# A change to a kernel

A Trainium2 kernel in Tile. Each change is traced through the code before it is run; then its result is given, and at the end why.

## The inputs

From the reference program:

~~~python
D_MODEL = 1024
BATCH = 1
SEQ = 512
DEPTH = 2
D_FF = 2816
NORM_EPS = 1e-6
FFN_RES_WEIGHT = 0.5
D_CONV = D_MODEL
CONV_WIDTH = 31
CONV_LN_EPS = 1e-5
MLA_HEADS = 8
Q_LORA = 512
KV_LORA = 256
QK_NOPE = 128
QK_ROPE = 64
V_HEAD = 128
ROPE_THETA = 10000.0
Q_BLOCK = 128
IN_COLS = 2 * D_CONV + Q_LORA + KV_LORA + QK_ROPE
OUT_COLS = D_CONV + MLA_HEADS * V_HEAD
RWKV_HEAD = 64
RWKV_HEADS = D_MODEL // RWKV_HEAD
DECAY_LORA = 64
AAA_LORA = 64
GATE_LORA = 128
RWKV_GN_EPS = 64e-5
N_SHIFT_MIX = 6
kernel_name = 'hybrid_conv_mla_rwkv7_macaron'
~~~

The reference program's inputs, by name, type and shape:

~~~text
x: float32 [1, 512, 1024]
positions: int32 [1, 512]
ffn_norm: float32 [2, 2, 1024]
ffn_w_gate: float32 [2, 2, 1024, 2816]
ffn_w_up: float32 [2, 2, 1024, 2816]
ffn_w_down: float32 [2, 2, 2816, 1024]
mix_norm_even: float32 [1, 1024]
w_in: float32 [1, 1024, 2880]
conv_w: float32 [1, 31, 1024]
conv_b: float32 [1, 1024]
conv_ln_g: float32 [1, 1024]
conv_ln_b: float32 [1, 1024]
q_norm: float32 [1, 512]
w_uq: float32 [1, 512, 1536]
kv_norm: float32 [1, 256]
w_ukv: float32 [1, 256, 2048]
w_out: float32 [1, 2048, 1024]
mix_norm_odd: float32 [1, 1024]
time_mu: float32 [1, 6, 1024]
w_r: float32 [1, 1024, 1024]
w_k: float32 [1, 1024, 1024]
w_v: float32 [1, 1024, 1024]
w_o: float32 [1, 1024, 1024]
w0: float32 [1, 1024]
w1: float32 [1, 1024, 64]
w2: float32 [1, 64, 1024]
a0: float32 [1, 1024]
a1: float32 [1, 1024, 64]
a2: float32 [1, 64, 1024]
g1: float32 [1, 1024, 128]
g2: float32 [1, 128, 1024]
k_k: float32 [1, 1024]
k_a: float32 [1, 1024]
r_k: float32 [1, 16, 64]
ln_x_g: float32 [1, 1024]
ln_x_b: float32 [1, 1024]
final_norm: float32 [1024]
~~~

## The kernel

This version passes the check below. Parts that the changes do not touch are left out, as marked.

~~~python
from contextlib import ExitStack, contextmanager
from itertools import zip_longest
import numpy as np
import concourse.bass as bass
import concourse.tile as tile
from concourse import mybir
from concourse.masks import make_identity
F32 = mybir.dt.float32
F32R = mybir.dt.float32r
I32 = mybir.dt.int32
AF = mybir.ActivationFunctionType
ALU = mybir.AluOpType
AX = mybir.AxisListType
P = 128
T = 512
D = 1024
KD = D // P
DFF = 2816
NJ = DFF // P
NORM_EPS = 1e-6
C = 64
NC = T // C
RAW, UNIT = 8, 4
PE_CONV = 4
CONV_STEPS = 1, 2, 5, 5, 5, 6, 6, 6, 6, 7
FIRST = 2
MIX_GROUPS = 1, 1, 1, 1, 1, 3
RWKV_GROUPS = 4, 4
PROJ_GROUPS = {"w_k": (2, 2, 2, 2), "w_r": (2, 2, 2, 2), "w_v": (2, 2, 2, 2)}
DECAY = float(np.exp(-0.5))
ROWS = slice(0, 64), slice(64, P)
class Weights:
    def __init__(self, k, src, nblocks, name):
        self.k, self.src, self.n, self.name = k, src, nblocks, name
        self.q = self.loaded = 0
        self.raws, self.raw, self.hi, self.lo = [], None, None, None
    def load(self):
        k, q = self.k, self.loaded
        u, c, m = q // 16, q % 16, min(RAW, self.n - q)
        raw = k.wpool.tile([P, RAW * P], F32, tag="raw", name=f"{self.name}r{q}", bufs=k.nraw)
        k.nc.sync.dma_start(out=raw[:, : m * P], in_=self.src[u, :, c * P : (c + m) * P])
        self.raws.append(raw)
        self.loaded += m
    def next(self, n=1):
        k, nc, q = self.k, self.k.nc, self.q
        if q % RAW == 0:
            if self.loaded == q:
                self.load()
            self.raw = self.raws.pop(0)
        if q % UNIT == 0:
            m = min(UNIT, self.n - q)
            part = self.raw[:, (q % RAW) * P : (q % RAW + m) * P]
            self.hi = k.wpool.tile([P, UNIT * P], F32R, tag="whi", name=f"{self.name}h{q}", bufs=k.nsplit)
            self.lo = k.wpool.tile([P, UNIT * P], F32R, tag="wlo", name=f"{self.name}l{q}", bufs=k.nsplit)
            nc.scalar.copy(out=self.hi[:, : m * P], in_=part)
            nc.vector.tensor_sub(self.lo[:, : m * P], part, self.hi[:, : m * P].bitcast(F32))
        self.q += n
        s = slice((q % UNIT) * P, (q % UNIT + n) * P)
        return self.hi[:, s], self.lo[:, s]
class Trunk:
    def __init__(self, tc, ctx, vecs):
        self.tc, self.nc = tc, tc.nc
        nc = self.nc
        self.cpool = ctx.enter_context(tc.tile_pool(name="consts", bufs=1))
        self.dram = ctx.enter_context(tc.tile_pool(name="scratch", bufs=1, space=bass.MemoryType.DRAM))
        self.vecs, self.vec = vecs, {}
        self.load_vectors(self.cpool, "norms")
        self.ident = self.cpool.tile([P, P], F32, name="ident")
        make_identity(nc, self.ident)
        self.ones = self.cpool.tile([P, P], F32, name="ones")
        nc.gpsimd.memset(self.ones, 1.0)
        self.mhalf = self.cpool.tile([P, 8], F32, name="mhalf")
        nc.scalar.activation(out=self.mhalf, in_=self.ones[:, 0:8], func=AF.Copy, scale=-0.5)
        self.rest_mu = self.cpool.tile([P, 6 * KD], F32, name="rest_mu")
        nc.vector.tensor_scalar(out=self.rest_mu, in0=self.col("time_mu", 0, 6 * KD), scalar1=-1.0, scalar2=1.0, op0=ALU.mult, op1=ALU.add)
        self.x = [self.cpool.tile([P, T], F32, name=f"x{f}") for f in range(KD)]
        self.n = 0
        self.nraw, self.nsplit = 3, 4
        self.wpool = ctx.enter_context(tc.tile_pool(name="weights", bufs=1))
        self.xpool = ctx.enter_context(tc.tile_pool(name="operands", bufs=1))
    @contextmanager
    def phase(self, name, bufs, banks):
        self.bufs = bufs
        with self.tc.tile_pool(name=name, bufs=1, reuse_waits="tile") as self.apool:
            with self.psum_banks(name, banks):
                yield
    @contextmanager
    def psum_banks(self, name, banks):
        self.banks = banks
        with self.tc.tile_pool(name=name + "_ps", bufs=1, space=bass.MemoryType.PSUM, reuse_waits="tile") as self.ps:
            yield
    def tile(self, name, tag="t", dt=F32, n=T):
        self.n += 1
        if tag == "xs":
            return self.xpool.tile([P, n], dt, tag=tag, name=f"{name}_{self.n}", bufs=16)
        return self.apool.tile([P, n], dt, tag=tag, name=f"{name}_{self.n}", bufs=self.bufs[tag])
    def small(self, name, n=4, dt=F32):
        self.n += 1
        return self.apool.tile([P, n], dt, tag=f"s{n}", name=f"{name}_{self.n}", bufs=self.bufs.get(f"s{n}", 8))
    def psum(self, name, tag="ps"):
        self.n += 1
        return self.ps.tile([P, T], F32, tag=tag, name=f"{name}_{self.n}", bufs=self.banks[tag])
    def col(self, name, k=0, n=1):
        part, c, _ = COLS[name]
        return self.vec[part][:, c + k : c + k + n]
    def load_vectors(self, pool, part):
        cols = PARTS[part]
        t = pool.tile([P, cols.stop - cols.start], F32, tag="vec", name="vec_" + part, bufs=1)
        self.nc.sync.dma_start(out=t, in_=self.vecs[:, cols])
        self.vec[part] = t
    def product(self, out, w, x, start, stop):
        nc = self.nc
        (wh, wl), (xh, xl) = w, x
        nc.tensor.matmul(out, lhsT=wh, rhs=xh, start=start, stop=False)
        nc.tensor.matmul(out, lhsT=wh, rhs=xl, start=False, stop=False)
        nc.tensor.matmul(out, lhsT=wl, rhs=xh, start=False, stop=stop)
    def split(self, src, name, tag):
        hi, lo = self.tile(name + "h", tag, F32R), self.tile(name + "l", tag, F32R)
        self.nc.scalar.copy(out=hi, in_=src)
        self.nc.vector.tensor_sub(lo, src, hi.bitcast(F32))
        return hi, lo
    def sum_squares(self, tiles, tag="t"):
        nc = self.nc
        sqs = []
        for x in tiles:
            sq = self.tile("sq", tag)
            nc.scalar.activation(out=sq, in_=x, func=AF.Square)
            if len(sqs) == 2:
                nc.vector.tensor_add(sqs[0], sqs[0], sqs.pop())
            sqs.append(sq)
        return sqs
    def token_mean(self, addends, count, tag="pt", eps=0.0):
        nc = self.nc
        ps = self.psum("tf", tag)
        for i, a in enumerate(addends):
            for b in range(4):
                nc.tensor.matmul(ps[:, b : b + 1], lhsT=a[:, b * P : (b + 1) * P], rhs=self.ones[:, 0:1],
                                 start=i + b == 0, stop=(i == len(addends) - 1), skip_group_check=True)
        m = self.small("tm")
        nc.vector.tensor_scalar(out=m, in0=ps[:, 0:4], scalar1=1.0 / count, scalar2=eps, op0=ALU.mult, op1=ALU.add)
        return m
    def inv_root(self, m, r=None):
        r = self.small("ir") if r is None else r
        self.nc.gpsimd.tensor_tensor(out=r, in0=m, in1=self.mhalf[:, 0:4], op=ALU.pow)
        return r
    def spread_psum(self, r, tag="t", bank="pt"):
        nc = self.nc
        dg = self.tile("dg", tag)
        for b in range(4):
            nc.vector.tensor_scalar_mul(dg[:, b * P : (b + 1) * P], self.ident, r[:, b : b + 1])
        ps = self.psum("bc", bank)
        nc.tensor.matmul(ps, lhsT=self.ones, rhs=dg, start=True, stop=True)
        return ps
    def await_norm(self, gain, last=False):
        self.n += 1
        self.gain, self.last, self.xs = gain, last, []
        self.squares = [self.cpool.tile([P, T], F32, tag="r", name=f"r{self.n}", bufs=2)]
    def finished(self, f):
        nc = self.nc
        g = self.col(self.gain, f)
        sq = self.tile("sq") if f else self.squares[0]
        if self.last:
            self.xs.append(self.tile("xg", "xs"))
        else:
            self.xs.append((self.tile("xh", "xs", F32R), self.tile("xl", "xs", F32R)))
# ... lines 166 to 175 left out
    def norm_column(self):
        rcol = self.cpool.tile([P, 4], F32, tag="rcol", name=f"rcol{self.n}", bufs=2)
        return self.inv_root(self.token_mean(self.squares, D, eps=NORM_EPS), rcol)
    def norm(self):
        rcol = self.norm_column()
        self.nc.vector.tensor_copy(self.squares[0], self.spread_psum(rcol))
        return self.squares[0], rcol
    def ffn(self, name, w_gu, w_down, coming, x=None, out=None):
        with self.phase(name, {"h": 2 * NJ, "t": 10}, {"ps": 6, "pt": 2}):
            gu = Weights(self, w_gu, 2 * NJ * KD, name + "gu")
            if x is not None:
                for f in range(KD):
                    self.nc.sync.dma_start(out=self.x[f], in_=x[:, f, :])
                    if f in (0, 2, 4):
                        gu.load()
                    self.finished(f)
            self.ffn_body(name, gu, w_down, coming, out)
    def dense_group(self, n, w, xs, tag="ps"):
        out = [self.psum("grp", tag) for _ in range(n)]
        for k, x in enumerate(xs):
            for ps in out:
                self.product(ps, w.next(), x, k == 0, k == len(xs) - 1)
        return out
    def ffn_body(self, name, gu, w_down, coming, out):
        nc = self.nc
        xs = self.xs
        dn = Weights(self, w_down, NJ * KD, name + "dn")
        first = self.dense_group(2 * FIRST, gu, xs)
        r, _ = self.norm()
        hs = []
        for j in range(NJ):
# ... lines 207 to 212 left out
            t = self.tile("t")
            nc.vector.tensor_mul(t, ps[0], r)
            s = self.tile("s")
            nc.scalar.activation(out=s, in_=t, func=AF.Silu)
            h = self.tile("h")
            nc.vector.tensor_mul(h, s, ps[1])
            hs.append(self.split(h, "h", "h"))
        self.await_norm(*coming)
        for f in range(KD):
            p = self.psum("d")
            self.dense(p, dn, hs)
            t = self.tile("t")
            nc.vector.scalar_tensor_tensor(out=t, in0=p, scalar=0.5, in1=r, op0=ALU.mult, op1=ALU.mult)
            nc.vector.tensor_add(self.x[f], self.x[f], t)
            self.finished(f)
            if self.last and f == 5:
                half = self.turned(0)
        if self.last:
            self.final(out, half)
    def rope_tables(self, pos):
        nc = self.nc
        pi = self.tile("pos", dt=I32)
        nc.sync.dma_start(out=pi, in_=pos.partition_broadcast(P))
        a, n, c = self.tile("ang"), self.tile("turn"), self.tile("red")
        self.cos, self.sin = self.tile("cos", "a"), self.tile("sin", "a")
        nc.vector.tensor_copy(a, pi)
        nc.vector.tensor_scalar_mul(a, a, self.col("inv_freq"))
        magic = 1.5 * 2.0**23
        nc.vector.tensor_scalar(out=n, in0=a, scalar1=1 / (2 * np.pi), scalar2=magic, op0=ALU.mult, op1=ALU.add)
        nc.vector.tensor_scalar_add(n, n, -magic)
        c1 = 6.28125
        c2 = float(np.float32(np.floor((2 * np.pi - c1) * 2**20) / 2**20))
        for part in (c1, c2, 2 * np.pi - c1 - c2):
            nc.vector.scalar_tensor_tensor(out=a, in0=n, scalar=-part, in1=a, op0=ALU.mult, op1=ALU.add)
        nc.vector.tensor_scalar(out=a, in0=a, scalar1=3.1415925, scalar2=-3.1415925, op0=ALU.min, op1=ALU.max)
        nc.vector.scalar_tensor_tensor(out=c, in0=a, scalar=-1.0, in1=a, op0=ALU.mult, op1=ALU.max)
        nc.scalar.activation(out=self.sin, in_=a, func=AF.Sin, scale=self.col("sign"))
        nc.scalar.activation(out=self.cos, in_=c, func=AF.Sin, scale=-1.0, bias=self.col("half_pi"))
    def rope(self, src, out):
        nc = self.nc
        sw, t = self.tile("sw"), self.tile("rt")
        nc.scalar.copy(out=sw[0:64, :], in_=src[64:128, :])
        nc.scalar.copy(out=sw[64:128, :], in_=src[0:64, :])
        nc.vector.tensor_mul(t, src, self.cos)
        nc.vector.tensor_mul(sw, sw, self.sin)
        nc.vector.tensor_add(out, t, sw)
    def latent(self, zs, gain, r, rcol):
        nc = self.nc
        m = self.token_mean(self.sum_squares(zs, "ln"), len(zs) * P, "pt")
        v, f = self.small("lv"), self.small("lf")
        nc.vector.tensor_mul(v, m, rcol)
        nc.vector.tensor_mul(v, v, rcol)
        nc.vector.tensor_scalar_add(v, v, NORM_EPS)
        nc.vector.tensor_mul(f, self.inv_root(v), rcol)
        rho = self.tile("rho", "ln")
        nc.vector.tensor_copy(rho, self.spread_psum(f, "ln", "pt"))
        out = []
        for k, z in enumerate(zs):
            nc.vector.scalar_tensor_tensor(out=z, in0=z, scalar=self.col(gain, k), in1=rho, op0=ALU.mult, op1=ALU.mult)
            out.append(self.split(z, "lat", "a"))
        return out
    def dense(self, out, w, xs):
        for i, x in enumerate(xs):
            self.product(out, w.next(), x, i == 0, i == len(xs) - 1)
    def mixer(self, pos, *args):
        with self.phase("mixer", {"a": 34, "cv": KD - PE_CONV, "ct": PE_CONV, "p": 10, "t": 5, "ln": 3, "s1": 12, f"s{3 * PE_CONV}": 1}, {"ps": 3, "sc": 2, "pt": 2, "wo": 1}):
            self.load_vectors(self.apool, "mixer")
            self.rope_tables(pos)
            self.conv_pad()
            self.causal_mask()
            self.mixer_body(*args)
    def causal_mask(self):
        nc = self.nc
        self.mask = self.apool.tile([P, T], F32, tag="mask", name="mask", bufs=1)
        nc.gpsimd.memset(self.mask, 0.0)
        nc.gpsimd.affine_select(out=self.mask[:, T - P :], in_=self.mask[:, T - P :], pattern=[[-1, P]],
                                compare_op=ALU.is_ge, fill=-1e30, base=0, channel_multiplier=1)
    def conv_pad(self):
        self.hd = self.dram.tile([PE_CONV, P, T + 3], F32, name="hd")
        z = self.small("pad", 3 * PE_CONV)
        self.nc.gpsimd.memset(z, 0.0)
        self.nc.sync.dma_start(out=self.hd[:, :, 0:3].rearrange("c p t -> p c t"), in_=z.rearrange("p (c t) -> p c t", t=3))
    def tap_weights(self, c):
        ws = []
        for g in range(2):
            d = self.tile("cd", "a").rearrange("p (m i) -> p m i", i=32)
            self.nc.vector.tensor_mul(d, self.col("conv_t", 32 * c + 16 * g, 16).unsqueeze(2).to_broadcast([P, 16, 32]),
                                      self.col("diag", 0, 32).unsqueeze(1).to_broadcast([P, 16, 32]))
            ws += [d[:, m] for m in range(16)]
        return ws
    def conv_taps(self, c, ws):
        nc = self.nc
        xs = []
        for g in range(4):
            src = self.hd[c, 32 * g : 32 * g + 32]
            xs.append(self.tile("cx", "xs"))
            self.nc.sync.dma_start(out=xs[g], in_=bass.AP(src.tensor, src.offset, [[1, 4], [T + 3, 32], [1, T]]))
        ps = self.psum("cv", "pt")
        for m in range(8):
            for g in range(4):
                nc.tensor.matmul(ps[32 * g : 32 * g + 32, 4 * m :], lhsT=ws[8 * g + m], rhs=xs[g][:, : T - 4 * m],
                                 start=m == 0, stop=m == 7, skip_group_check=True)
        out = self.tile("cv", "ct")
        nc.scalar.activation(out=out, in_=ps, func=AF.Identity, bias=self.col("conv_b", c))
        return out
    def mixer_body(self, w_in, w_uq, w_uk, w_uv, w_out_attn, w_out_conv, coming):
        nc = self.nc
        scale = (128 + 64) ** -0.5
        xs = self.xs
        w = Weights(self, w_in, 23 * KD, "win")
        z = []
        first = self.dense_group(3, w, xs)
        r, rcol = self.norm()
        for i in range(6):
            if i < 3:
                ps = first[i]
            else:
                ps = self.psum("lat")
                self.dense(ps, w, xs)
            z.append(self.tile("z", "a"))
            nc.scalar.copy(out=z[i], in_=ps)
        ps = self.psum("kpe")
        self.dense(ps, w, xs)
        kr = self.tile("kr")
        nc.vector.tensor_mul(kr, ps, r)
        self.rope(kr, kr)
        kpe = []
        for par in range(2):
            kpe.append(self.tile("kpe", "a"))
            nc.vector.tensor_scalar_mul(kpe[par], kr, self.col("parity", par))
        hc = []
        taps = [self.tap_weights(0)]
        for c in range(KD):
            if c == 0:
                xq = self.latent(z[:4], "q_norm", r, rcol)
                xkv = self.latent(z[4:], "kv_norm", r, rcol)
            pa, pg = self.psum("ca"), self.psum("cg", "sc")
            self.dense(pa, w, xs)
            self.dense(pg, w, xs)
            t = self.tile("gl")
            nc.vector.tensor_mul(t, pg, r)
            nc.scalar.activation(out=t, in_=t, func=AF.Tanh, scale=0.5)
            nc.vector.scalar_tensor_tensor(out=t, in0=t, scalar=1.0, in1=r, op0=ALU.add, op1=ALU.mult)
            h = self.tile("hc", "a") if c >= PE_CONV else t
            nc.vector.scalar_tensor_tensor(out=h, in0=pa, scalar=0.5, in1=t, op0=ALU.mult, op1=ALU.mult)
            hc.append(h)
            if c < PE_CONV:
                self.nc.sync.dma_start(out=self.hd[c, :, 3:], in_=h)
        wv = Weights(self, w_uv, 16, "wuv")
        v = [[None] * 2 for _ in range(4)]
        for g in range(2):
            wb = [wv.next(4) for _ in range(2)]
            for b in range(4):
                ps = self.psum("v")
                for k in range(2):
                    xh, xl = (a[:, b * P : (b + 1) * P] for a in xkv[k])
                    wh, wl = wb[k]
# ... lines 370 to 372 left out
                v[b][g] = self.tile("v", "a")
                nc.scalar.copy(out=v[b][g], in_=ps)
        wq, wk = Weights(self, w_uq, 12 * 4, "wuq"), Weights(self, w_uk, 16, "wuk")
        def scores(h):
            nonlocal qpe
            if h % 2 == 0:
                ps = self.psum("qpe")
                self.dense(ps, wq, xq)
                qpe = self.tile("qpe", "p")
                self.rope(ps, qpe)
            psq, psk = self.psum("qn"), self.psum("kn")
            self.dense(psq, wq, xq)
            self.dense(psk, wk, xkv)
            qn, kn = self.tile("qn", "p"), self.tile("kn", "p")
            nc.scalar.copy(out=qn, in_=psq)
            nc.scalar.copy(out=kn, in_=psk)
            out = []
            for i in range(4):
                n, q = (i + 1) * P, slice(i * P, (i + 1) * P)
                ps = self.psum("sc", "sc")
                nc.tensor.matmul(ps[:, :n], lhsT=qn[:, q], rhs=kn[:, :n], start=True, stop=False)
                nc.tensor.matmul(ps[:, :n], lhsT=qpe[:, q], rhs=kpe[h % 2][:, :n], start=False, stop=True)
                p = self.tile("p", "p")
                low, den = self.small("low", 1), self.small("den", 1)
                nc.vector.tensor_tensor_reduce(out=p[:, :n], in0=ps[:, :n], in1=self.mask[:, T - n :], scale=-scale,
                                               scalar=3e38, op0=ALU.add, op1=ALU.min, accum_out=low)
                nc.scalar.activation(out=p[:, :n], in_=p[:, :n], func=AF.Exp, scale=-1.0, bias=low, accum_out=den)
                nc.vector.reciprocal(den, den)
                nc.scalar.activation(out=p[:, :n], in_=p[:, :n], func=AF.Copy, scale=den)
                out.append(p)
            return out
        def values(h, probs):
            po = self.psum("o")
            for i, p in enumerate(probs):
                n, q = (i + 1) * P, slice(i * P, (i + 1) * P)
                pt = self.psum("pt", "pt")
                for b in range(i + 1):
                    nc.tensor.transpose(pt[:, b * P : (b + 1) * P], p[:, b * P : (b + 1) * P], self.ident)
                pT = self.tile("pT")
                nc.scalar.copy(out=pT[:, :n], in_=pt[:, :n])
                for b in range(i + 1):
                    nc.tensor.matmul(po[:, q], lhsT=v[b][h // 4][:, (h % 4) * P : (h % 4 + 1) * P],
                                     rhs=pT[:, b * P : (b + 1) * P], start=(b == 0), stop=(b == i))
            return self.split(po, "o", "xs")
        qpe, os = None, []
        probs = scores(0)
        cs = [self.conv_taps(c, taps[c] if c < len(taps) else self.tap_weights(c)) for c in range(PE_CONV)]
        conv = self.conv_out(hc, cs, w_out_conv)
        for h in range(8):
            after = scores(h + 1) if h < 7 else None
            os.append(values(h, probs))
            probs = after
            for _ in range(CONV_STEPS.count(h)):
                next(conv)
        for _ in conv:
            pass
        wo = Weights(self, w_out_attn, KD * KD, "woa")
        self.await_norm(*coming)
        self.close(wo, os, MIX_GROUPS, "ps")
    def close(self, w, xs, groups, tag, old=None):
        f = 0
        for n in groups:
            for ps in self.dense_group(n, w, xs, tag):
                self.nc.vector.tensor_add(self.x[f], (old or self.x)[f], ps)
                self.finished(f)
                f += 1
    def conv_out(self, hc, cs, w_out):
        nc = self.nc
        for c in range(PE_CONV, KD):
            a = self.tile("cv", "cv")
            nc.vector.tensor_scalar(out=a, in0=hc[c], scalar1=self.col("conv_w", 31 * c + 30), scalar2=self.col("conv_b", c),
                                    op0=ALU.mult, op1=ALU.add)
            for s in range(1, 31):
                nc.vector.scalar_tensor_tensor(out=a[:, s:], in0=hc[c][:, : T - s], scalar=self.col("conv_w", 31 * c + 30 - s),
                                               in1=a[:, s:], op0=ALU.mult, op1=ALU.add)
            cs.append(a)
        yield
        mu = self.spread_psum(self.token_mean(cs, D, "wo"), "ln", "wo")
        for a in cs:
            nc.vector.tensor_sub(a, a, mu)
        rs = self.spread_psum(self.inv_root(self.token_mean(self.sum_squares(cs, "ln"), D, "wo", 1e-5)), "ln", "wo")
        ys = []
        for c, a in enumerate(cs):
            nc.vector.scalar_tensor_tensor(out=a, in0=a, scalar=self.col("conv_ln_g", c), in1=rs, op0=ALU.mult, op1=ALU.mult)
            nc.scalar.activation(out=a, in_=a, func=AF.Silu, bias=self.col("conv_ln_b", c))
            ys.append(self.split(a, "cy", "a"))
        yield
        wo = Weights(self, w_out, KD * KD, "woc")
        for f in range(KD):
            ps = self.psum("wo", "wo")
            self.dense(ps, wo, ys)
            nc.vector.tensor_add(self.x[f], self.x[f], ps)
            yield
    def time_mix(self, src, coming):
        bufs = {"t": 13, "s": 6, "mx": 2, "q": 4, "so0": 2, "so1": 2, "m": 3}
        with self.phase("rwkv", bufs, {"ps": 2, "xy": 4, "pt": 2}):
            self.load_vectors(self.apool, "rwkv")
            self.recur(*self.time_mix_inputs(src), coming)
    def keep(self, name, dt=F32, n=T):
        return self.apool.tile([P, n], dt, tag=name, name=name, bufs=1)
    def time_mix_inputs(self, src):
        nc = self.nc
        def derived(name, src, mul, add):
            out = self.keep(name, n=src.shape[1])
            nc.vector.tensor_scalar(out=out, in0=src, scalar1=mul, scalar2=add, op0=ALU.mult, op1=ALU.add)
            return out
        self.half_w0 = derived("half_w0", self.col("w0", 0, KD), 0.5, 0.0)
# ... lines 480 to 483 left out
        self.resets = self.apool.tile([P, T], F32, tag="resets", name="resets", bufs=1)
# ... lines 485 to 489 left out
        self.kbd = self.dram.tile([NC, 2, P, 4, 2, C], F32, name="kbd")
        self.ard = self.dram.tile([NC // 2, 4, P, 2, 2, 2 * C], F32, name="ard")
        self.ebd, self.ud = (self.dram.tile([NC // 2, 2, P, 4, 2 * C], F32, name=n) for n in ("ebd", "ud"))
        self.ld = [self.dram.tile([C, 2, 4, NC, C], F32, name=f"ld{g}") for g in range(2)]
        self.td = [self.dram.tile([P, 32, 32], F32, name=f"td{g}") for g in range(2)]
        self.tnd = [self.dram.tile([64, 32, 32], F32, name=f"tnd{g}") for g in range(2)]
        spill = self.dram.tile([KD, P, T], F32, name="spill")
        for k in range(KD):
            self.nc.sync.dma_start(out=spill[k], in_=self.x[k])
        hid, hg = self.lora_hidden(src["w_lora1"])
        xn = self.x
        w = {n: Weights(self, src[n], m, n) for n, m in
             (("w_r", 64), ("w_k", 64), ("w_v", 64), ("w_o", 64), ("w_g2", 8))}
        high = self.tc.high_priority
# ... lines 504 to 508 left out
        raw, *wa = (self.tile("wa", "q", dt, n=KD * P) for dt in (F32, F32R, F32R))
        self.nc.sync.dma_start(out=raw, in_=src["w_wa"])
        nc.scalar.copy(out=wa[0], in_=raw)
        nc.vector.tensor_sub(wa[1], raw, wa[0].bitcast(F32))
        vectors = []
# ... lines 514 to 521 left out
        for f in range(KD):
            ps = next(r)
            with high():
                self.readout(f, self.receptance(f, ps, self.tile("ro", "s")))
# ... lines 526 to 534 left out
    def gates(self, hg, w):
        nc = self.nc
        self.gate = []
        for f in range(KD):
            ps = self.psum("g2", "xy")
            self.product(ps, w.next(), hg, True, True)
            if f % 2 == 0:
                self.gate.append(self.tile("gate", "q", n=2 * T).rearrange("p (f t) -> p f t", f=2))
            nc.scalar.activation(out=self.gate[f // 2][:, f % 2], in_=ps, func=AF.Copy, scale=self.col("ln_x_g", f))
            nc.vector.scalar_tensor_tensor(out=self.ys[f], in0=self.ys[f], scalar=self.col("ln_x_b", f), in1=ps, op0=ALU.add, op1=ALU.mult)
    def time_mix_output(self, w, spill, coming):
        nc = self.nc
        old = []
        for k in range(KD):
            old.append(self.tile("xo"))
            self.nc.sync.dma_start(out=old[k], in_=spill[k])
        gated = []
        for f in range(KD):
            gated.append(self.split(self.ys[f], "yo", "xs"))
        self.await_norm(*coming)
        self.close(w, gated, RWKV_GROUPS, "xy", old)
    def project(self, xn, m, w, groups):
        xs = []
        for n in groups:
            out = [self.psum("pr", "xy") for _ in range(n)]
            for k in range(KD):
                if len(xs) <= k:
                    xs.append(self.mix_tile(xn, m, k))
                for ps in out:
                    self.product(ps, w.next(), xs[k], k == 0, k == KD - 1)
            yield from out
    def mix_tile(self, xn, i, k):
        c = KD * i + k
        nc = self.nc
        hi, lo = (self.tile(n, "xs", F32R) for n in ("xmh", "xml"))
        t = self.tile("mx", "mx")
        nc.scalar.activation(out=t, in_=xn[k], func=AF.Copy, scale=self.rest_mu[:, c : c + 1])
        nc.vector.scalar_tensor_tensor(out=t[:, 1:], in0=xn[k][:, : T - 1], scalar=self.col("time_mu", c), in1=t[:, 1:],
                                       op0=ALU.mult, op1=ALU.add)
        nc.scalar.copy(out=hi, in_=t)
        nc.vector.tensor_sub(lo, t, hi.bitcast(F32))
        return hi, lo
    def decays(self, f, w, hid):
        nc = self.nc
        pw, pa = self.psum("w", "xy"), self.psum("a", "xy")
        for n, (wp, hp) in enumerate(((0, 0), (0, 1), (1, 0))):
# ... lines 581 to 583 left out
        s, a, gate, nkk = (self.tile(n) for n in ("s", "a", "gate", "nkk"))
# ... lines 585 to 599 left out
        pd, be = self.pb[:, f, :T], self.pb[:, f, T:]
# ... lines 601 to 603 left out
        nc.scalar.copy(out=e.rearrange("p (h v) -> p h v", v=64), in_=n.unsqueeze(2).to_broadcast([P, 8, 64]))
# ... lines 605 to 618 left out
        nc.scalar.copy(out=a, in_=self.chunk_products(be, nkk))
        for j in range(2):
            self.nc.sync.dma_start(out=self.ld[g][:, j, i], in_=a[ROWS[1 - j]].rearrange("p (c t) -> p c t", c=NC))
    def receptance(self, f, pr, ro):
        nc = self.nc
        nc.vector.scalar_tensor_tensor(out=self.ys[f], in0=pr, scalar=self.col("r_k", f), in1=self.ys[f], op0=ALU.mult, op1=ALU.mult)
        nc.vector.tensor_mul(ro, pr, self.pb[:, f, :T])
        return ro
    def readout(self, f, ro):
        nc = self.nc
        self.by_chunk(self.ard[:, f // 2, :, f % 2, 1], ro)
        eb = self.tile("eb", "s")
        nc.vector.tensor_mul(eb.rearrange("p (c t) -> p c t", c=NC), self.chunk_products(self.pb[:, f, T:], ro).rearrange("p (c t) -> p c t", c=NC),
                             self.col("mask", C, C).unsqueeze(1).to_broadcast([P, NC, C]))
        self.by_chunk(self.ebd[:, f // 4, :, f % 4], eb)
    def by_chunk(self, out, t):
        self.nc.sync.dma_start(out=out.rearrange("c p t -> p c t"), in_=t.rearrange("p (c t) -> p c t", c=out.shape[0]))
    def chunk_products(self, a, b):
        ps = self.psum("ab")
        for c in range(NC):
            t = slice(c * C, c * C + C)
            for j in range(2):
                self.nc.tensor.matmul(ps[ROWS[1 - j], t], lhsT=a[ROWS[j], t], rhs=b[ROWS[j], t], start=True, stop=True)
        return ps
    def solve(self, g):
        nc = self.nc
        lt = self.tile("ls", "q", n=1024).rearrange("p (s t) -> p s t", s=32)
        tt = self.tile("ts", "q", n=1024).rearrange("p (s t) -> p s t", s=32)
# ... lines 647 to 651 left out
        for j in range(31):
            shape = [P, j + 1, 31 - j]
            o = self.tile("so", f"so{g}", n=256)[:, : (j + 1) * (31 - j)].rearrange("p (s t) -> p s t", s=j + 1)
# ... lines 655 to 657 left out
        for h in range(4):
            t = slice(8 * h, 8 * h + 8)
            tn = self.tile("tn", f"so{g}", n=256).rearrange("p (t s) -> p t s", s=32)
            nc.scalar.copy(out=tn[0:64], in_=tt[0:64, :, t].rearrange("p s t -> p t s"))
            self.nc.sync.dma_start(out=self.tnd[g][:, t], in_=tn[0:64])
    def merge(self, g):
        nc = self.nc
        us = [self.tile("u", "q", n=2 * T).rearrange("p (x t) -> p x t", t=C) for _ in range(2)]
# ... lines 666 to 671 left out
        lq, tq, uq, zq = (self.tile(n).rearrange("p (x t) -> p x t", t=32) for n in ("lq", "tq", "uq", "zq"))
# ... lines 673 to 677 left out
        ps = self.psum("z")
# ... lines 679 to 682 left out
        nc.scalar.copy(out=zq.rearrange("p x t -> p (x t)"), in_=ps)
# ... lines 684 to 692 left out
    def values(self, f, pv):
# ... lines 694 to 697 left out
        vf = self.tile("vf")
        nc.scalar.copy(out=vf, in_=pv)
        ps = self.psum("vt")
# ... lines 701 to 708 left out
        ps = self.psum("bo", "pt")
        nc.tensor.matmul(ps, lhsT=self.col("same", 0, P), rhs=self.ys[f], start=True, stop=True)
        y = self.ys[f]
        nc.vector.tensor_mul(y, vf, ps)
    def head_sums(self, x):
        ps = self.psum("hs")
        for b in range(4):
            self.nc.tensor.matmul(ps[:, 2 * b : 2 * b + 2], lhsT=x[:, b * P : (b + 1) * P], rhs=self.col("same", 0, P)[:, ::64],
                                  start=True, stop=True)
        return ps[:, 0:8]
    def lora_hidden(self, w_lora):
        nc = self.nc
        raw = [self.wpool.tile([P, RAW * P], F32, tag="raw", name=f"wl1_{h}", bufs=self.nraw) for h in range(2)]
# ... lines 722 to 724 left out
        for k in range(KD):
            w = raw[k // 4][:, (k % 4) * 256 : (k % 4 + 1) * 256]
            for shift in range(2):
                wm = self.wpool.tile([P, UNIT * P], F32R, tag=("whi", "wlo")[shift], name=f"wm{k}{shift}", bufs=self.nsplit)
# ... lines 729 to 743 left out
        t = self.tile("hid")
        hid, gate = ([self.keep(n + p, F32R) for p in "hl"] for n in ("hid", "hg"))
        def combine(t, cur, prev):
            before = self.tile("hp")
            nc.vector.tensor_mul(t, cur, r)
            nc.vector.tensor_mul(before, prev, r)
            nc.vector.tensor_add(t[:, 1:], t[:, 1:], before[:, : T - 1])
        combine(t, *hs[:2])
        nc.scalar.activation(out=t[0:64], in_=t[0:64], func=AF.Tanh)
        nc.scalar.copy(out=hid[0], in_=t)
        nc.vector.tensor_sub(hid[1], t, hid[0].bitcast(F32))
        t = self.tile("hg")
# ... lines 756 to 758 left out
        nc.scalar.copy(out=gate[0], in_=t)
        nc.vector.tensor_sub(gate[1], t, gate[0].bitcast(F32))
        return hid, gate
    def recur(self, hg, w, spill, coming):
# ... lines 763 to 771 left out
        def load(p, b):
            ar = [self.tile("ar", "xs").rearrange("p (i j t) -> p i j t", i=2, j=2) for _ in range(2)]
            eb = self.tile("ebt", "xs").rearrange("p (i t) -> p i t", i=4)
            for t, src in ((ar[0], self.ard[p, 2 * b]), (ar[1], self.ard[p, 2 * b + 1]), (eb, self.ebd[p, b])):
                self.nc.sync.dma_start(out=t, in_=src)
            loaded[b] = ar, eb
        def load_inverse(p, b):
            inverse[b] = self.tile("ut", "xs").rearrange("p (i t) -> p i t", i=4)
            self.nc.sync.dma_start(out=inverse[b], in_=self.ud[p, b])
        def half(t, r=slice(0, P)):
            return t[r, 0:256].rearrange("p (i v) -> p i v", i=4)
        def before(c, b):
            kb = self.tile("kb", "s").rearrange("p (i j t) -> p i j t", i=4, j=2)
# ... lines 785 to 792 left out
            bt = self.tile("bt")
# ... lines 794 to 797 left out
            m = half(self.tile("m", "m", n=256))
            ps = ps.rearrange("p (i t) -> p i t", i=4)
            def mask(r, part):
                return self.col("mask", C * part, C)[r].unsqueeze(1).to_broadcast([r.stop - r.start, 4, C])
# ... lines 802 to 811 left out
        def chain(c, b, ar, kb, bt, xy):
# ... lines 813 to 817 left out
            y, sq, xp = self.tile("y"), self.tile("ysq"), self.tile("xp")
# ... lines 819 to 846 left out
            for i, j, r, x in pairs:
                nc.tensor.matmul(xv[hi, i, j], lhsT=kb[:, i, j], rhs=self.uv[:, 4 * b + i, c, j], start=False, stop=True,
                                 skip_group_check=True)
            for j in range(2):
                nc.scalar.copy(out=half(y, ROWS[j]), in_=xv[hi, :, j])
            nc.scalar.activation(out=half(sq), in_=half(y), func=AF.Square)
            n = self.small("gn", 4)
            nc.vector.tensor_reduce(out=n, in_=half(sq), axis=AX.X, op=ALU.add)
            nc.vector.tensor_scalar(out=n, in0=n, scalar1=1.0 / 64, scalar2=64e-5, op0=ALU.mult, op1=ALU.add)
            self.inv_root(n, n)
            nc.vector.tensor_mul(half(y), half(y), n.unsqueeze(2).to_broadcast([P, 4, 64]))
            ys[c, b] = y
        def after(c, b):
            yt, y = self.psum("yt", "pt"), ys.pop((c, b))
            for r in ROWS:
                for i in range(4):
                    nc.tensor.matmul(yt[r, 64 * i : 64 * i + 64], lhsT=y[r, 64 * i : 64 * i + 64], rhs=self.ident[r, r], start=True, stop=True,
                                     is_transpose=r.start == 0)
            g = self.tile("gy")
            fs, ts = slice(4 * b, 4 * b + 4), slice(c * C, c * C + C)
            for i in range(2):
                nc.vector.tensor_mul(half(g)[:, 2 * i : 2 * i + 2], half(yt)[:, 2 * i : 2 * i + 2], self.gate[2 * b + i][:, :, ts])
            nc.vector.tensor_add(self.yall[:, fs, ts], self.yall[:, fs, ts], half(g))
        ready, ys = {(0, b): before(0, b) for b in range(2)}, {}
        self.gates(hg, w["w_g2"])
        for c in range(NC):
            if c + 1 < NC:
                ready.update({(c + 1, b): before(c + 1, b) for b in range(2)})
            for _ in zip_longest(*(chain(c, b, *ready.pop((c, b))) for b in range(2))):
                pass
            for n in (c - 1, c) if c == NC - 1 else (c - 1,) if c else ():
                for b in range(2):
                    after(n, b)
        self.time_mix_output(w["w_o"], spill, coming)
    def turned(self, h):
        ps = [self.psum("xt", "ps" if h == 0 or b < 3 else "pt") for b in range(4)]
        for i in range(4):
            for b in range(4):
                self.nc.tensor.transpose(ps[b][:, i * P : (i + 1) * P], self.xs[4 * h + i][:, b * P : (b + 1) * P], self.ident)
        return ps
    def final(self, out, ps):
        nc = self.nc
        r = self.norm_column()
        ps += self.turned(1)
        for i, p in enumerate(ps):
            h, b = i // 4, i % 4
            y = self.tile("y")
            if i % 2:
                nc.scalar.activation(out=y, in_=p, func=AF.Copy, scale=r[:, b : b + 1])
            else:
                nc.vector.tensor_scalar_mul(y, p, r[:, b : b + 1])
            nc.sync.dma_start(out=out[b * P : (b + 1) * P, h * T : (h + 1) * T], in_=y)
def trunk(tc, ins, out):
    with ExitStack() as ctx:
        k = Trunk(tc, ctx, ins["vecs"])
        k.await_norm("ffn_norm00")
        k.ffn("ffn00", ins["gu00"], ins["dn00"], ("mix_norm_even",), ins["x"])
        k.mixer(ins["positions"], *(ins[n] for n in ("w_in", "w_uq", "w_uk", "w_uv", "w_out_attn", "w_out_conv")), ("ffn_norm01",))
        k.ffn("ffn01", ins["gu01"], ins["dn01"], ("ffn_norm10",))
        k.ffn("ffn10", ins["gu10"], ins["dn10"], ("mix_norm_odd",))
        k.time_mix(ins, ("ffn_norm11",))
        k.ffn("ffn11", ins["gu11"], ins["dn11"], ("final_norm", True), out=out)
COLS = {}
PARTS = {
    "norms": [(f"ffn_norm{l}{i}", KD) for l in range(2) for i in range(2)] + [(n, KD) for n in ("final_norm", "mix_norm_even", "mix_norm_odd")] + [("time_mu", 6 * KD)],
    "mixer": [("conv_w", 31 * KD), ("conv_t", 32 * PE_CONV), ("diag", 32), ("conv_b", KD), ("conv_ln_g", KD), ("conv_ln_b", KD), ("q_norm", 4),
              ("kv_norm", 2), ("inv_freq", 1), ("sign", 1), ("half_pi", 1), ("parity", 2)],
    "rwkv": [("w0", KD), ("a0", KD), ("k_k", KD), ("k_a", KD), ("r_k", KD),
             ("ln_x_g", KD), ("ln_x_b", KD), ("mask", P), ("center", P), ("same", P)],
}
def _col_layout():
    n = 0
    for part, names in PARTS.items():
        start = n
        for name, width in names:
            COLS[name] = part, n - start, n
            n += width
        PARTS[part] = slice(start, n)
    return n
NCOLS = _col_layout()
def pack_vectors(inp):
    v = np.zeros((P, NCOLS), np.float32)
    def put(name, rows):
        a = np.asarray(rows, np.float32)
        v[:, COLS[name][2] : COLS[name][2] + a.shape[1]] = a
    def channels(name, a):
        put(name, np.asarray(a).reshape(-1, P).T)
    for l in range(2):
        for i in range(2):
            channels(f"ffn_norm{l}{i}", inp["ffn_norm"][l, i])
    for name in ("mix_norm_even", "conv_b", "conv_ln_g", "conv_ln_b", "q_norm", "kv_norm"):
        channels(name, inp[name][0])
    put("conv_w", np.asarray(inp["conv_w"][0]).T.reshape(KD, P, 31).transpose(1, 0, 2).reshape(P, -1))
    taps = np.pad(np.asarray(inp["conv_w"][0]), ((1, 0), (0, 0)))[::-1].reshape(8, 4, KD, 4, 32)[:, ::-1, :PE_CONV]
    put("conv_t", taps.transpose(1, 4, 2, 3, 0).reshape(P, -1))
    put("diag", np.arange(P)[:, None] % 32 == np.arange(32)[None, :])
    for name in ("mix_norm_odd", "w0", "a0", "k_k", "k_a", "r_k", "ln_x_g", "ln_x_b"):
        channels(name, inp[name][0])
    channels("time_mu", inp["time_mu"][0])
    channels("final_norm", inp["final_norm"])
    p = np.arange(P)
    s, t = p[:, None] % C, np.arange(C)[None, :]
    put("mask", np.concatenate([s < t, s <= t], 1))
    same = p[:, None] // 64 == p[None, :] // 64
    put("center", np.eye(P) - same / 64)
    put("same", same)
    freq = np.float32(1) / (np.float32(10000) ** (np.arange(0, 64, 2, dtype=np.float32) / np.float32(64)))
    put("inv_freq", freq[p % 32][:, None])
    put("sign", np.where(p < 64, -1.0, 1.0)[:, None])
    put("half_pi", np.full((P, 1), np.pi / 2))
    put("parity", np.stack([(p // 32) % 2 == 0, (p // 32) % 2 == 1], 1))
    return v
def pack_blocks(blocks):
    out = np.zeros((-(-len(blocks) // 16), P, 2048), np.float32)
    for q, b in enumerate(blocks):
        out[q // 16, :, (q % 16) * P : (q % 16 + 1) * P] = b
    return out
def grouped(outputs, nk, *sizes):
    n = 0
    while n < len(outputs):
        size, *sizes = sizes or [1]
        yield from ((k, o) for k in range(nk) for o in outputs[n : n + size])
        n += size
def pack_weights(inp):
    def block(w, k, c):
        return w[k * P : (k + 1) * P, c * P : (c + 1) * P]
    out = {}
    for l in range(2):
        for i in range(2):
            g, u, d = (np.asarray(inp[n][l, i]) for n in ("ffn_w_gate", "ffn_w_up", "ffn_w_down"))
            gu = [(w, j) for j in range(NJ) for w in (g, u)]
            out[f"gu{l}{i}"] = pack_blocks([block(w, k, j) for k, (w, j) in grouped(gu, KD, 2 * FIRST)])
            out[f"dn{l}{i}"] = pack_blocks([block(d, j, f) for f in range(KD) for j in range(NJ)])
    w = np.asarray(inp["w_in"][0])
    half = np.arange(32)
    kpe = 2816 + np.concatenate([half, half, 32 + half, 32 + half])
    cols = [np.arange(2048 + i * P, 2048 + (i + 1) * P) for i in range(6)] + [kpe]
    for c in range(KD):
        cols += [np.arange(c * P, (c + 1) * P), np.arange(1024 + c * P, 1024 + (c + 1) * P)]
    out["w_in"] = pack_blocks([w[k * P : (k + 1) * P][:, c] for k, c in grouped(cols, KD, 3)])
    w = np.asarray(inp["w_uq"][0])
    cols = []
    for pair in range(4):
        a, b = 2 * pair * 192, (2 * pair + 1) * 192
        cols.append(np.concatenate([a + 128 + half, b + 128 + half, a + 160 + half, b + 160 + half]))
        cols += [a + np.arange(P), b + np.arange(P)]
    out["w_uq"] = pack_blocks([w[k * P : (k + 1) * P][:, c] for c in cols for k in range(4)])
    w = np.asarray(inp["w_ukv"][0])
    out["w_uk"] = pack_blocks([block(w, k, 2 * h) for h in range(8) for k in range(2)])
    out["w_uv"] = pack_blocks([block(w, k, 2 * (4 * g + h) + 1) for g in range(2) for k in range(2) for h in range(4)])
    w = np.asarray(inp["w_out"][0])
    out["w_out_attn"] = pack_blocks([block(w, 8 + k, f) for k, f in grouped(list(range(KD)), KD, *MIX_GROUPS)])
    out["w_out_conv"] = pack_blocks([block(w, k, f) for f in range(KD) for k in range(KD)])
    for n in ("w_r", "w_k", "w_v"):
        w = np.asarray(inp[n][0])
        out[n] = pack_blocks([block(w, k, c) for k, c in grouped(list(range(KD)), KD, *PROJ_GROUPS[n])])
    w = np.asarray(inp["w_o"][0])
    out["w_o"] = pack_blocks([block(w, k, f) for k, f in grouped(list(range(KD)), KD, *RWKV_GROUPS)])
    w = np.concatenate([np.asarray(inp[n][0]) for n in ("w1", "a1", "g1")], 1)
# ... lines 1006 to 1011 left out
def kernel(**inputs):
    import concourse.bacc as bacc
    from concourse.bass_utils import run_bass_kernel_spmd
    inp = {k: np.asarray(v) for k, v in inputs.items()}
# ... lines 1016 to 1020 left out
    ins = {k: nc.dram_tensor(k, a.shape, mybir.dt.from_np(a.dtype), kind="ExternalInput").ap() for k, a in arrays.items()}
    out = nc.dram_tensor("out", (T, D), F32, kind="ExternalOutput").ap()
# ... lines 1023 to 1027 left out
~~~

## The check

Each version is built for the chip and then run in the instruction-level simulator with its race detector on. The run must end, and the outputs must be finite and agree with the reference within bounds. A version can fail by a data race, a semaphore race, a deadlock, NaN or inf, wrong values, a read of memory that it has not written, or a refusal by the build. The simulator fills memory that was never written with NaN and refuses most reads of bytes that still belong to an earlier tile. Tile gives a tile its slot at its first write; tiles of one tag take their slots in the order in which the code first writes them, while other ready work may be reordered; a deadlock over slots is found when the kernel is built.

## Change 1, to the kernel above

~~~diff
--- before.py
+++ after.py
@@ -22,7 +22,8 @@
 NC = T // C
 RAW, UNIT = 8, 4
 PE_CONV = 4
-CONV_STEPS = 1, 2, 5, 5, 5, 6, 6, 6, 6, 7
+DVE_CONV = KD - PE_CONV
+CONV_STEPS = 0, 1, 2, 3, 3, 4, 5, 5, 6, 7
 FIRST = 2
 MIX_GROUPS = 1, 1, 1, 1, 1, 3
 RWKV_GROUPS = 4, 4
@@ -275,7 +276,7 @@
         for i, x in enumerate(xs):
             self.product(out, w.next(), x, i == 0, i == len(xs) - 1)
     def mixer(self, pos, *args):
-        with self.phase("mixer", {"a": 34, "cv": KD - PE_CONV, "ct": PE_CONV, "p": 10, "t": 5, "ln": 3, "s1": 12, f"s{3 * PE_CONV}": 1}, {"ps": 3, "sc": 2, "pt": 2, "wo": 1}):
+        with self.phase("mixer", {"a": 34, "cv": DVE_CONV, "ct": PE_CONV, "p": 10, "t": 5, "ln": 3, "s1": 12, f"s{6 * PE_CONV}": 1}, {"ps": 3, "sc": 2, "pt": 2, "wo": 1}):
             self.load_vectors(self.apool, "mixer")
             self.rope_tables(pos)
             self.conv_pad()
@@ -288,32 +289,41 @@
         nc.gpsimd.affine_select(out=self.mask[:, T - P :], in_=self.mask[:, T - P :], pattern=[[-1, P]],
                                 compare_op=ALU.is_ge, fill=-1e30, base=0, channel_multiplier=1)
     def conv_pad(self):
-        self.hd = self.dram.tile([PE_CONV, P, T + 3], F32, name="hd")
-        z = self.small("pad", 3 * PE_CONV)
+        self.hd = self.dram.tile([PE_CONV, P, 2, T // 2 + 3], F32, name="hd")
+        z = self.small("pad", 6 * PE_CONV)
         self.nc.gpsimd.memset(z, 0.0)
-        self.nc.sync.dma_start(out=self.hd[:, :, 0:3].rearrange("c p t -> p c t"), in_=z.rearrange("p (c t) -> p c t", t=3))
-    def tap_weights(self, c):
-        ws = []
-        for g in range(2):
-            d = self.tile("cd", "a").rearrange("p (m i) -> p m i", i=32)
-            self.nc.vector.tensor_mul(d, self.col("conv_t", 32 * c + 16 * g, 16).unsqueeze(2).to_broadcast([P, 16, 32]),
-                                      self.col("diag", 0, 32).unsqueeze(1).to_broadcast([P, 16, 32]))
-            ws += [d[:, m] for m in range(16)]
-        return ws
-    def conv_taps(self, c, ws):
-        nc = self.nc
-        xs = []
-        for g in range(4):
-            src = self.hd[c, 32 * g : 32 * g + 32]
-            xs.append(self.tile("cx", "xs"))
-            self.nc.sync.dma_start(out=xs[g], in_=bass.AP(src.tensor, src.offset, [[1, 4], [T + 3, 32], [1, T]]))
+        for c in range(PE_CONV):
+            self.nc.sync.dma_start(out=self.hd[c, :, :, 0:3], in_=z[:, 6 * c : 6 * c + 6].rearrange("p (f t) -> p f t", f=2))
+    def conv_taps(self, c):
+        nc = self.nc
+        n, row = T // 2, T // 2 + 3
         ps = self.psum("cv", "pt")
-        for m in range(8):
-            for g in range(4):
-                nc.tensor.matmul(ps[32 * g : 32 * g + 32, 4 * m :], lhsT=ws[8 * g + m], rhs=xs[g][:, : T - 4 * m],
-                                 start=m == 0, stop=m == 7, skip_group_check=True)
+        for half in range(2):
+            d = self.tile("cd", "a")
+            nc.vector.tensor_mul(d.rearrange("p (m i) -> p m i", i=16),
+                                 self.col("conv_t", 64 * c + 32 * half, 32).unsqueeze(2).to_broadcast([P, 32, 16]),
+                                 self.col("diag", 0, 16).unsqueeze(1).to_broadcast([P, 32, 16]))
+            xs = []
+            for i in range(4):
+                if i % 2 == 0:
+                    x = self.tile("cx", "a")
+                xs.append(x[:, n * (i % 2) : n * (i % 2) + n])
+                src = self.hd[c, 64 * half + 16 * i : 64 * half + 16 * i + 16]
+                nc.sync.dma_start(out=xs[i], in_=bass.AP(src.tensor, src.offset, [[2 * row, 16], [1, 4], [row, 2], [1, n]]))
+            for m in range(4):
+                for i in range(4):
+                    nc.tensor.matmul(ps[32 * i : 32 * i + 32, n * half + 4 * m : n * half + n], lhsT=d[:, 128 * i + 32 * m : 128 * i + 32 * m + 32],
+                                     rhs=xs[i][:, : n - 4 * m], start=m == 0, stop=m == 3, skip_group_check=True)
+        e = self.tile("ce", "t")
+        nc.scalar.copy(out=e, in_=ps)
+        ps = self.psum("cp", "pt")
+        for f in range(2):
+            for half in range(2):
+                nc.tensor.matmul(ps[ROWS[half], n * f : n * f + n], lhsT=self.col("pick", 64 * f, 64), rhs=e[:, n * half : n * half + n],
+                                 start=True, stop=True, skip_group_check=True)
         out = self.tile("cv", "ct")
-        nc.scalar.activation(out=out, in_=ps, func=AF.Identity, bias=self.col("conv_b", c))
+        nc.scalar.activation(out=out.rearrange("p (u f) -> p f u", f=2), in_=ps.rearrange("p (f u) -> p f u", f=2), func=AF.Identity,
+                             bias=self.col("conv_b", DVE_CONV + c))
         return out
     def mixer_body(self, w_in, w_uq, w_uk, w_uv, w_out_attn, w_out_conv, coming):
         nc = self.nc
@@ -340,8 +350,7 @@
         for par in range(2):
             kpe.append(self.tile("kpe", "a"))
             nc.vector.tensor_scalar_mul(kpe[par], kr, self.col("parity", par))
-        hc = []
-        taps = [self.tap_weights(0)]
+        hc, cs = [], []
         for c in range(KD):
             if c == 0:
                 xq = self.latent(z[:4], "q_norm", r, rcol)
@@ -353,11 +362,15 @@
             nc.vector.tensor_mul(t, pg, r)
             nc.scalar.activation(out=t, in_=t, func=AF.Tanh, scale=0.5)
             nc.vector.scalar_tensor_tensor(out=t, in0=t, scalar=1.0, in1=r, op0=ALU.add, op1=ALU.mult)
-            h = self.tile("hc", "a") if c >= PE_CONV else t
-            nc.vector.scalar_tensor_tensor(out=h, in0=pa, scalar=0.5, in1=t, op0=ALU.mult, op1=ALU.mult)
-            hc.append(h)
-            if c < PE_CONV:
-                self.nc.sync.dma_start(out=self.hd[c, :, 3:], in_=h)
+            if c < DVE_CONV:
+                hc.append(self.tile("hc", "a"))
+                nc.vector.scalar_tensor_tensor(out=hc[c], in0=pa, scalar=0.5, in1=t, op0=ALU.mult, op1=ALU.mult)
+            else:
+                pa, t = (x.rearrange("p (u f) -> p f u", f=2) for x in (pa, t))
+                h = self.tile("hp").rearrange("p (f u) -> p f u", f=2)
+                nc.vector.scalar_tensor_tensor(out=h, in0=pa, scalar=0.5, in1=t, op0=ALU.mult, op1=ALU.mult)
+                self.nc.sync.dma_start(out=self.hd[c - DVE_CONV, :, :, 3:], in_=h)
+                cs.append(self.conv_taps(c - DVE_CONV))
         wv = Weights(self, w_uv, 16, "wuv")
         v = [[None] * 2 for _ in range(4)]
         for g in range(2):
@@ -416,7 +429,6 @@
             return self.split(po, "o", "xs")
         qpe, os = None, []
         probs = scores(0)
-        cs = [self.conv_taps(c, taps[c] if c < len(taps) else self.tap_weights(c)) for c in range(PE_CONV)]
         conv = self.conv_out(hc, cs, w_out_conv)
         for h in range(8):
             after = scores(h + 1) if h < 7 else None
@@ -438,14 +450,14 @@
                 f += 1
     def conv_out(self, hc, cs, w_out):
         nc = self.nc
-        for c in range(PE_CONV, KD):
-            a = self.tile("cv", "cv")
+        cs = [self.tile("cv", "cv") for _ in range(DVE_CONV)] + cs
+        for c in range(DVE_CONV):
+            a = cs[c]
             nc.vector.tensor_scalar(out=a, in0=hc[c], scalar1=self.col("conv_w", 31 * c + 30), scalar2=self.col("conv_b", c),
                                     op0=ALU.mult, op1=ALU.add)
             for s in range(1, 31):
                 nc.vector.scalar_tensor_tensor(out=a[:, s:], in0=hc[c][:, : T - s], scalar=self.col("conv_w", 31 * c + 30 - s),
                                                in1=a[:, s:], op0=ALU.mult, op1=ALU.add)
-            cs.append(a)
         yield
         mu = self.spread_psum(self.token_mean(cs, D, "wo"), "ln", "wo")
         for a in cs:
@@ -909,7 +921,7 @@
 COLS = {}
 PARTS = {
     "norms": [(f"ffn_norm{l}{i}", KD) for l in range(2) for i in range(2)] + [(n, KD) for n in ("final_norm", "mix_norm_even", "mix_norm_odd")] + [("time_mu", 6 * KD)],
-    "mixer": [("conv_w", 31 * KD), ("conv_t", 32 * PE_CONV), ("diag", 32), ("conv_b", KD), ("conv_ln_g", KD), ("conv_ln_b", KD), ("q_norm", 4),
+    "mixer": [("conv_w", 31 * KD), ("conv_t", 64 * PE_CONV), ("diag", 16), ("pick", P), ("conv_b", KD), ("conv_ln_g", KD), ("conv_ln_b", KD), ("q_norm", 4),
               ("kv_norm", 2), ("inv_freq", 1), ("sign", 1), ("half_pi", 1), ("parity", 2)],
     "rwkv": [("w0", KD), ("a0", KD), ("k_k", KD), ("k_a", KD), ("r_k", KD),
              ("ln_x_g", KD), ("ln_x_b", KD), ("mask", P), ("center", P), ("same", P)],
@@ -937,9 +949,14 @@
     for name in ("mix_norm_even", "conv_b", "conv_ln_g", "conv_ln_b", "q_norm", "kv_norm"):
         channels(name, inp[name][0])
     put("conv_w", np.asarray(inp["conv_w"][0]).T.reshape(KD, P, 31).transpose(1, 0, 2).reshape(P, -1))
-    taps = np.pad(np.asarray(inp["conv_w"][0]), ((1, 0), (0, 0)))[::-1].reshape(8, 4, KD, 4, 32)[:, ::-1, :PE_CONV]
-    put("conv_t", taps.transpose(1, 4, 2, 3, 0).reshape(P, -1))
-    put("diag", np.arange(P)[:, None] % 32 == np.arange(32)[None, :])
+    q, m, f = np.ogrid[:8, :4, :2]
+    back = 8 * m + 6 + f - q
+    taps = np.pad(np.asarray(inp["conv_w"][0])[::-1], ((0, 1), (0, 0)))[np.where((back < 0) | (back > 30), 31, back)]
+    taps = taps.reshape(8, 4, 2, KD, 8, 16)[:, :, :, DVE_CONV:]
+    put("conv_t", taps.transpose(5, 0, 3, 4, 1, 2).reshape(P, -1))
+    i = np.arange(P)
+    put("diag", i[:, None] // 8 == np.arange(16)[None, :])
+    put("pick", (i // 16 % 2 * 64 + i // 32 * 16 + i % 16)[:, None] == i[None, :])
     for name in ("mix_norm_odd", "w0", "a0", "k_k", "k_a", "r_k", "ln_x_g", "ln_x_b"):
         channels(name, inp[name][0])
     channels("time_mu", inp["time_mu"][0])
~~~

### Trace

1. Hunks in order.
 - Constants: `DVE_CONV` = 4; `CONV_STEPS` becomes 0,1,2,3,3,4,5,5,6,7.
 - `mixer`: small tag s12 becomes s24; "a" stays at 34 slots, "wo" at one bank.
 - `conv_pad`: `hd` becomes [4,128,2,259], with four pad DMAs.
 - `conv_taps`: per half, one `cd` and two `cx` in tag "a" (previously `cx` in "xs"), two "pt" banks, `ce` in "t", output in "ct".
 - `mixer_body`: chunks 0..3 go to `hc`, chunks 4..7 to `hd` and `conv_taps` inside the loop.
 - `conv_out`: the `cv` tiles come before the passed `cs`.
 - `COLS`: conv_t 256, diag 16, pick 128. `pack_vectors` matches these.

2. Tap arithmetic. `hd[c,p,f,3+u]` = h[2u+f]. The source AP `[[2*row,16],[1,4],[row,2],[1,n]]` puts partition 8j+q, with q=2o+f, at h[2u+q-6]. Shifted by 4m columns it is h[2u-8m+q-6], so for output parity f the lag is 8m+6+f-q, which is exactly `back`. For f=0 the lags are -1..30; for f=1, 0..31. Lags -1 and 31 map to the zero row 31. The reversed array gives conv_w[30-back], as the vector path uses at shift s. Values agree.

3. Layouts. The transpose gives partition 8j+q and column 64c+8i8+2m+f. `d[:, 128*i+32*m ...]` is 32 columns in order (f,j), so `ps` row 32i+16f+j is channel 64half+16i+j. `pick` sends that row to column 64f+16i+j. The second matmul therefore writes row 64half+16i+j at column n*f+u, and the activation interleaves u and f. The bias is `DVE_CONV + c`. The channel order in `conv_out` is 0..3, then 4..7. Correct.

4. PSUM bits. Half 1's `start` clears the bits of half 0's columns in the same quadrants, but half 0 has issued its last matmul by then, and only bits are cleared. The `pick` matmuls are single-shot into disjoint columns. By the Trainium skill's page on PSUM, the data stay.

5. Operands. The load's source has four dims where earlier ones had three; its destination is 128 x 256, with matching count 16·4·2·256. The Trainium skill does not say what the builder allows there, so a small doubt remains. Compute operands start at 0, 32, 64 or 96, and GpSimd does not touch PSUM.

6. Space. Consts 1664+16384+4096+64; weights 12288+16384; operands 32768; sum 83648. Mixer: a 69632, cv 8192, ct 8192, p 20480, t 10240, ln 6144, vec 683·4=2732 padded to 2752, mask 2048, smalls 384+256+96. About 0.7 KiB is left; it fits by this sum.

7. Unwritten reads. Columns 0..2 of `hd` come from `z`, the rest from `h`. `pick` lies in the mixer part, loaded by `load_vectors`. The bytes are written before use.

8. Slots of "a" during the loop. Live: cos, sin, 2 kpe, 8 xq, 4 xkv = 16, and up to 4 hc = 20. Each `conv_taps` adds 6 transient tiles; the six z die after `latent`. The 8 v make 28. Under 34, transients recycle.

9. Does the earlier `conv_out` schedule still find slots? Counts per head: h=0 once (vector conv), h=1 once (norm and `self.split(a, "cy", "a")`, 16 tiles), h=2 once (f0), h=3 twice (f1, f2), h=4 once, h=5 twice, h=6 once, h=7 once. Ten in all, matching ten yields.
 At h=1, live in "a" without hc: cos, sin 2, kpe 2, xq 8, xkv 4, v 8 = 24. Only 10 slots serve the 16 cy tiles, so cy waits. Other work may go ahead, so this alone is not fatal.

10. What releases more? `v[b][0]` serves heads 0..3 and dies after values(3), at h=3; that frees 4, giving 14 for cy, seven pairs. cos and sin are read by `rope` until scores(6); kpe[0] until scores(6), kpe[1] until scores(7); xq and xkv by every scores until 7; `v[b][1]` by heads 4..7. So 20 stay held until at least scores(6), and ys[7] has no slot before then.

11. Can scores(5) and scores(6) run before f0 finishes? Weight tiles "whi"/"wlo" have 4 slots, first written in code order. f0 takes woc groups g0, g1; scores(4) follows at h=3; then f1 takes g2, g3 and f2 takes g4, g5; scores(5) at h=4 comes after these.
 g0 is consumed with ys[0..3]. g1 needs ys[7], so it keeps its slot. f1 wants `self.psum("wo", "wo")`, but "wo" has one bank and f0's partial sum holds it, so g2 and g3 cannot be consumed, nor g4. g1, g2, g3, g4 fill all four slots and g5 waits.
 `self.dense(psq, wq, xq)` of scores(5) needs a fresh wuq group (four blocks per head), queued behind g5. It cannot start.

12. The cycle: f0 waits for ys[7]; ys[7] waits for an "a" slot freed at scores(6) at the earliest; scores(6) follows scores(5) in weight order; scores(5) waits for weight slots held for f0..f2.
 Cross-check on the former schedule: f0, f1, f2 came at h=5 after scores(6), when the holders were kpe[1], xq 8, xkv 4, v 4 = 17, leaving 17 ≥ 16. That count explains why it passes, so the accounting holds.

13. Do omitted lines matter? Lines 370 to 372 of `mixer_body` sit inside the v loop's matmul part, and those of `finished` and others are not guessed at. Every "a" holder counted is visible in printed lines.

14. Weighing. The convolution rewrite is arithmetically right and fits. The four-dim DMA is an open doubt. The slot cycle follows from 34 slots, one "wo" bank and four weight slots on any order Tile may choose; the build is expected to stop on a deadlock over slots.

Verdict before the run: it deadlocks (chance of passing: 7 in 100).

### Result

The version deadlocked.

~~~text
DeadlockException: Deadlock detected!
Tile woch16_5061 (needed by I-5063, InstTensorCopy from kernel.py::56) is waiting for a slot of tag 'whi' of pool 'weights' (bufs=4); all of that tag's slots are held by woch12_5041, woch4_4867, woch8_5025, wukh8_4931.
Tile wocr24_5202 (needed by I-5203, InstDMACopy from kernel.py::42) is waiting for a slot of tag 'raw' of pool 'weights' (bufs=3); all of that tag's slots are held by wocr16_5059, wukr8_4929, wuqr32_5096.
Tile wo_568_5022 (needed by I-5029, InstMatmult from kernel.py::115) is waiting for a slot of tag 'wo' of pool 'mixer_ps' (bufs=1); all of that tag's slots are held by wo_532_4848.
Tile cyh_499_4739 (needed by I-4741, InstTensorCopy from kernel.py::120) is waiting for a slot of tag 'a' of pool 'mixer' (bufs=34); all of that tag's slots are held by cos_227_2783, cyh_485_4697, cyh_487_4703, cyh_489_4709, cyh_491_4715, cyh_493_4721, cyh_495_4727, cyh_497_4733, cyl_486_4698, cyl_488_4704, cyl_490_4710, cyl_492_4716, cyl_494_4722, cyl_496_4728, cyl_498_4734, kpe_250_3091, kpe_251_3093, lath_264_3134, lath_266_3139, lath_268_3144, lath_270_3149, lath_282_3186, lath_284_3191, latl_265_3135, latl_267_3140, latl_269_3145, latl_271_3150, latl_283_3187, latl_285_3192, sin_228_2784, [cut]
If the tiles on a line above must be live at the same time, raise bufs= for their tag or give some of them another tag.
  line 1040, in kernel: with tile.TileContext(nc, schedule_with_timeline_sim=True) as tc:
~~~

## Trying a fix

Steps 9 to 12 found it. The tag 'a' line lists 30 holders before its cut, 14 of them cy tiles, so `cyh_499` waits; f0's `wo_532` holds 'wo', and `woch4`, `woch8`, `woch12`, `wukh8` fill 'whi'. `CONV_STEPS` must put f0 behind scores(6).

~~~diff
--- before.py
+++ after.py
@@ -24,5 +24,5 @@
 PE_CONV = 4
 DVE_CONV = KD - PE_CONV
-CONV_STEPS = 0, 1, 2, 3, 3, 4, 5, 5, 6, 7
+CONV_STEPS = 0, 1, 5, 5, 5, 6, 6, 6, 6, 7
 FIRST = 2
 MIX_GROUPS = 1, 1, 1, 1, 1, 3
~~~

f0 now comes at h=5, behind scores(6). By then `kpe[1]`, 8 xq, 4 xkv and 4 v hold 17 of 34 'a' slots, leaving 17 for 16 cy tiles. Early vector taps and the norm at h=0 and h=1 need no weights; the ten steps remain ten. No space is added. The rewritten convolution's four-dimensional DMA and values remain untested in simulation, a moderate risk. Chance of passing: 86 in 100.

The patched version was refused by the build.

~~~text
ValueError: Unable to balance aps with more than 3 dims for APs cx_308_3579 and hd_2796 with shapes [128, 1, 1, 256] and [16, 4, 2, 256]; aps [[512, 128], [1, 1], [1, 1], [1, 256]] and [[518, 16], [1, 4], [259, 2], [1, 256]]
  Generated at kernel.py:312
  line 1040, in kernel: with tile.TileContext(nc, schedule_with_timeline_sim=True) as tc:
~~~

### A second try, on top of the first

The run shows that the slot deadlock is gone and that a fault it hid now appears: the doubt of step 5. The message names `cx_308` and `hd_2796`. The source has four dims that cannot merge in the order given, [518, 16], [1, 4], [259, 2], [1, 256], because the offset of step 1 stands between channel and parity; the destination is 128 partitions of 256. The change's `bass.AP` in `conv_taps` set it off. Since `2 * row` is 518 and `row` is 259, channel and parity are one dim of 32 steps of 259 once they are adjacent. Partition 8j+q must then become 8j+4f+o, where the lag still uses q = 2o+f, so `back` on the host needs the same order. `diag` divides by 8 and stands. One copy per block remains; the pad and `hp` copies have three dims.

~~~diff
--- before.py
+++ after.py
@@ -310,5 +310,5 @@
                 xs.append(x[:, n * (i % 2) : n * (i % 2) + n])
                 src = self.hd[c, 64 * half + 16 * i : 64 * half + 16 * i + 16]
-                nc.sync.dma_start(out=xs[i], in_=bass.AP(src.tensor, src.offset, [[2 * row, 16], [1, 4], [row, 2], [1, n]]))
+                nc.sync.dma_start(out=xs[i], in_=bass.AP(src.tensor, src.offset, [[row, 32], [1, 4], [1, n]]))
             for m in range(4):
                 for i in range(4):
@@ -951,5 +951,5 @@
     put("conv_w", np.asarray(inp["conv_w"][0]).T.reshape(KD, P, 31).transpose(1, 0, 2).reshape(P, -1))
     q, m, f = np.ogrid[:8, :4, :2]
-    back = 8 * m + 6 + f - q
+    back = 8 * m + 6 + f - 2 * (q % 4) - q // 4
     taps = np.pad(np.asarray(inp["conv_w"][0])[::-1], ((0, 1), (0, 0)))[np.where((back < 0) | (back > 30), 31, back)]
     taps = taps.reshape(8, 4, 2, KD, 8, 16)[:, :, :, DVE_CONV:]
~~~

The source now has three dims, 32·4·256 against 128·256, the form of the earlier passing load of 4·32·512. Each partition's data and tap weights change order together, so the sums keep their terms, and lags still run from -1 to 31. The furthest source element is 31·259+258, inside 32·259. No slot or byte is added. Numeric agreement and ordering of the `hd` traffic have yet to be run, which leaves a small risk. Chance of passing: 88 in 100.

The patched version passed the check.

The run confirms both repairs together, with values and races checked in the simulator; it was not run on a chip. They cure both faults. Given up: the earlier places of the output steps f0 to f5, which are back at h=5 and h=6; the change had left f6 at h=6 and f7 at h=7. The first two steps keep h=0 and h=1. No run tested either schedule edit or copy edit alone to a pass. The first try's "must put f0 behind scores(6)" is too strong: f0 alone at h=4 was not tried.

## Why change 1 failed

Two rules decide the case. Tiles of one tag are first written in the order in which the code writes them, as the check's text says, so work queued earlier can hold back the very call that would free its slots. Before the change, f0 came after `scores(6)`, when 17 "a" slots were free for 16 cy tiles; the patched schedule puts f0 there again.

The second rule is in the build's refusal: a copy's two access patterns must balance within three dims. Before the change the source had an offset, a channel and a time dim, and the destination one row per partition, so it fitted. The change added a parity dim, and with the offset between channel and parity nothing could merge. Any order of a block's 128 partitions gives the same sum if the tap weights follow it, so reordering both to one whose source fits three dims costs no copy and no byte.

On a chip. The build stops while the instructions are being ordered, so no program exists and nothing reaches a chip.

The trace in hindsight. The forecast of a deadlock was right. Steps 10 to 12 decided it: 20 holders, seven cy pairs, one "wo" bank. Step 11 is false in "g1, g2, g3, g4 fill all four slots and g5 waits": the holders are `woch4`, `woch8`, `woch12` and `wukh8`, so g4 (`woch16`) is the waiter. Step 12 repeats this in "weight slots held for f0..f2"; they are held for f0, f1 and `scores(5)`. Step 11's "four blocks per head" holds for odd heads; even heads take eight wuq blocks. Step 4's "disjoint columns" is inexact: the `pick` matmuls of the two halves share columns for one f and differ in partitions, `ROWS[half]`, so they are still disjoint. Step 5's doubt was a real second fault, which the deadlock hid: the build refused the four-dim source once the schedule was mended. The patched version keeps the sizes that step 6 summed, so its fit is settled. Its pass also bears out the tap arithmetic of step 2, with the partitions in the order 8j+4f+o.

To carry over. When work is moved earlier among Tile tiles that share tags, recount at the new place the live holders of every shared tag, including a partly used weight group kept for a later call, and check that whatever frees them is not queued behind the moved work. Count the dims of each rewritten copy too, after merging what can merge: a deadlock can hide a copy that the build refuses.
